# A change to a kernel

A Trainium2 kernel in raw Bass. Each change is traced through the code before it is run; then its result is given, and at the end why.

## The inputs

From the reference program:

~~~python
D_MODEL = 1024
BATCH = 1
SEQ = 1024
DEPTH = 1
DEC_BATCH = 8
DEC_SEQ = 1
PAST_LEN = 8192
PAGE_SIZE = 128
MIX_WIDTH = D_MODEL
SB_WIDTH = MIX_WIDTH // 2
SSM_WIDTH = MIX_WIDTH - SB_WIDTH
SB_HEAD_DIM = 64
SB_HEADS = SB_WIDTH // SB_HEAD_DIM
SB_BIAS_INIT = -8.0
SSM_GROUP = 16
SSM_GROUPS = SSM_WIDTH // SSM_GROUP
SSM_STATE = 64
D_FF = 2816
N_MEM = 256
X_HEADS = 4
X_HEAD_DIM = D_MODEL // X_HEADS
Q_BLOCK = 128
EPS = 1e-6
DT_MIN = 0.001
DT_MAX = 0.1
A_RE_CLIP = -1e-4
kernel_name = 'hymba_stickbreak_s5_macaron_step'
F32 = jnp.float32
~~~

The reference program's inputs, by name, type and shape:

~~~text
x_prompt: float32 [1, 1024, 1024]
x_sample: float32 [8, 1, 1024]
cache_k: float32 [1, 640, 128, 8, 64]
cache_v: float32 [1, 640, 128, 8, 64]
state_ssm_re: float32 [1, 8, 32, 64]
state_ssm_im: float32 [1, 8, 32, 64]
cache_mem_k: float32 [1, 8, 256, 4, 256]
cache_mem_v: float32 [1, 8, 256, 4, 256]
page_table: int32 [8, 64]
mem_prompt: float32 [1, 256, 1024]
g_ffn1: float32 [1, 1024]
w_ffn1_gate: float32 [1, 1024, 2816]
w_ffn1_up: float32 [1, 1024, 2816]
w_ffn1_down: float32 [1, 2816, 1024]
g_mix: float32 [1, 1024]
w_in: float32 [1, 1024, 2048]
sb_bias: float32 [1, 8]
ssm_a_re: float32 [1, 32, 64]
ssm_a_im: float32 [1, 32, 64]
ssm_log_dt: float32 [1, 32]
ssm_b_re: float32 [1, 32, 64, 16]
ssm_b_im: float32 [1, 32, 64, 16]
ssm_c_re: float32 [1, 32, 16, 64]
ssm_c_im: float32 [1, 32, 16, 64]
ssm_d: float32 [1, 512]
w_glu: float32 [1, 512, 512]
b_glu: float32 [1, 512]
g_sb_out: float32 [1, 512]
g_ssm_out: float32 [1, 512]
w_out: float32 [1, 1024, 1024]
g_xattn: float32 [1, 1024]
g_mem: float32 [1, 1024]
w_xq: float32 [1, 1024, 1024]
w_xk: float32 [1, 1024, 1024]
w_xv: float32 [1, 1024, 1024]
w_xo: float32 [1, 1024, 1024]
g_ffn2: float32 [1, 1024]
w_ffn2_gate: float32 [1, 1024, 2816]
w_ffn2_up: float32 [1, 1024, 2816]
w_ffn2_down: float32 [1, 2816, 1024]
g_final: float32 [1024]
~~~

## The kernel

This version passes the check below. Parts that the changes do not touch are left out, as marked.

~~~python
import math
from contextlib import ExitStack
import concourse.bass as bass
from concourse import mybir
from concourse.alu_op_type import AluOpType as ALU
F32 = mybir.dt.float32
F32R = mybir.dt.float32r
I32 = mybir.dt.int32
ACT = mybir.ActivationFunctionType
AX = mybir.AxisListType
ds = bass.ds
P = 128
EPS = 1e-6
KD = 8
NP = 1024
NS = 8
NT = NP + NS
D = 1024
# ... lines 19 to 21 left out
PROMPT_TILES = [(0, 512), (512, 512)]
# ... lines 23 to 26 left out
class Stream:
    def __init__(self, k, name, width=D, more=()):
        self.k, self.width = k, width
        self.slots = [k.raw[:, r] for r in range(RAW_RING)] + list(more)
        self.ring = len(self.slots)
        self.begun = name in k.landed_ahead
        self.landed = list(k.landed_ahead[name]) if self.begun else []
        self.landed += [k.sem(f"{name}_landed{r}") for r in range(len(self.landed), self.ring)]
        self.hi_done = k.sem(f"{name}_hi_done")
        self.lo_done = k.sem(f"{name}_lo_done")
# ... lines 37 to 40 left out
    def load(self, eng, n, c, src, shape=None):
        if self.begun and isinstance(n, int) and n < RAW_RING:
            return
        eng.wait_ge(self.lo_done, n + 1)
        s = self.slot(n, c)
        dst = self.slots[s][:, 0:self.width]
        if shape:
            dst = dst.rearrange("p (k m) -> p k m", k=shape)
        eng.dma_start(dst, src).then_inc(self.landed[s], 16)
# ... lines 50 to 53 left out
    def hi(self, act, n, c, turn, free=None, used=None):
        s = self.slot(n, c)
        act.wait_ge(self.landed[s], 16 * (n // self.ring + 1 if isinstance(n, int) else turn))
        if free is not None:
            act.wait_ge(free, used)
        act.activation(self.k.whi[c % W_RING][:, 0:self.width], self.slots[s][:, 0:self.width], ACT.Copy).then_inc(self.hi_done, 1)
    def lo(self, dve, n, c):
        dve.wait_ge(self.hi_done, n + 1)
        dve.tensor_tensor(self.k.wlo[c % W_RING][:, 0:self.width], self.slots[self.slot(n, c)][:, 0:self.width],
                          self.k.whi[c % W_RING][:, 0:self.width].bitcast(F32), ALU.subtract).then_inc(self.lo_done, 1)
# ... lines 64 to 80 left out
class Late:
    def __init__(self, k, name, tiles, src, gain, hi, lo, square=None, acc=None, root=None, mean=None, banks=(), blocks=KD,
                 first=1):
        self.k, self.tiles, self.src, self.gain, self.blocks, self.first_sums = k, tiles, src, gain, blocks, first
        self.has_root = root is not None
        self.hi_, self.lo_, self.square_, self.acc, self.root, self.mean_, self.banks = hi, lo, square, acc, root, mean, banks
        self.hi_done, self.lo_done, self.squared, self.added, self.summed, self.averaged, self.rooted, self.inverse = (
            k.sem(f"{name}_{s}") for s in ("hi_done", "lo_done", "squared", "added", "summed", "averaged", "rooted", "inverse"))
# ... lines 89 to 91 left out
    def count(self):
        return len(self.tiles) * self.blocks
    def hi(self, act, m):
        t, k, t0, n = self.at(m)
        act.activation(self.hi_[:, k, t0:t0 + n], self.src(k, t0, n), ACT.Copy, scale=self.gain(k)).then_inc(self.hi_done, 1)
    def lo(self, v, m):
        t, k, t0, n = self.at(m)
        v.wait_ge(self.hi_done, m + 1)
        v.scalar_tensor_tensor(out=self.lo_[:, k, t0:t0 + n], in0=self.src(k, t0, n), scalar=self.gain(k),
                               in1=self.hi_[:, k, t0:t0 + n].bitcast(F32), op0=ALU.mult, op1=ALU.subtract).then_inc(self.lo_done, 1)
    def operand(self, pe, t, k):
        pe.wait_ge(self.lo_done, t * self.blocks + k + 1)
    def squares(self, act, t):
        t0, n = self.tiles[t]
# ... lines 106 to 112 left out
    def adds(self, v, t):
# ... lines 114 to 121 left out
    def sums(self, pe, t):
        n = self.tiles[t][1]
        pe.wait_ge(self.added, (t + 1) * (self.blocks - 1))
        if t >= len(self.banks):
            pe.wait_ge(self.averaged, t - len(self.banks) + 1)
        pe.matmul(self.k.ps[self.banks[t % len(self.banks)]][:, 0:n], self.k.ones[:, :], self.acc[:, t, 0:n],
                  start=True, stop=True).then_inc(self.summed, 1)
    def roots(self, act, t):
        t0, n = self.tiles[t]
        act.wait_ge(self.summed, t + 1)
        act.activation(self.mean_[:, t, 0:n], self.k.ps[self.banks[t % len(self.banks)]][:, 0:n], ACT.Copy, scale=1.0 / (self.blocks * P),
                       bias=EPS).then_inc(self.averaged, 1)
        act.wait_ge(self.averaged, t + 1)
        act.activation(self.root[:, t0:t0 + n], self.mean_[:, t, 0:n], ACT.Abs_reciprocal_sqrt).then_inc(self.rooted, 1)
    def invert(self, v, t):
        t0, n = self.tiles[t]
# ... lines 138 to 146 left out
        t0, n = self.tiles[t]
        return self.root[:, t0:t0 + n]
class Final:
# ... lines 150 to 154 left out
    def __init__(self, k, tiles, acc, square):
        self.k, self.tiles, self.acc, self.square = k, tiles, acc, square
        self.flat = acc[:, :, :].rearrange("p t n -> p (t n)")
        self.scaled = k.place("y_T", [P, KD, NT], 0)
        self.rows = k.place("y_rows", [P, 9, D], 32.25)
        self.mean, self.root, self.step = (k.at(f"y_{n}", [P, 9]) for n in ("mean", "root", "step"))
        self.gained, self.squared, self.added, self.summed, self.averaged, self.rooted, self.inverse, self.turned, self.out_act, \
            self.out_dve, self.stored = (k.sem(f"y_{s}") for s in (
# ... lines 163 to 165 left out
    def square_of(self, act, m):
        t, k = divmod(m, KD)
        t0, n = self.tiles[t]
# ... lines 169 to 171 left out
        act.activation(self.square[:, j % 2, 0:n] if k else self.acc[:, t, 0:n], self.k.xT[:, k, t0:t0 + n], ACT.Square).then_inc(self.squared, 1)
    def gain_of(self, act, m):
        t, k = divmod(m, KD)
        t0, n = self.tiles[t]
        act.activation(self.scaled[:, k, t0:t0 + n], self.k.xT[:, k, t0:t0 + n], ACT.Copy,
                       scale=self.k.gains[:, 5, k:k + 1]).then_inc(self.gained, 1)
    def add_of(self, v, m):
# ... lines 179 to 181 left out
        if k:
# ... lines 183 to 185 left out
            v.tensor_tensor(self.acc[:, t, 0:n], self.acc[:, t, 0:n], self.square[:, j % 2, 0:n], ALU.add).then_inc(self.added, 1)
    def sums(self, pe, g):
        b, m, p = self.GROUPS[g]
        pe.wait_ge(self.added, self.TILES_BEFORE[g] * (KD - 1))
        if 0 < g < 3:
            pe.wait_ge(self.averaged, g)
        for j in range(b, b + m):
            i = pe.matmul(self.k.ps[self.SUM_BANK[g]][0:p, j:j + 1], self.flat[:, j * P:j * P + p], self.k.ones[:, 0:1], start=True, stop=True)
        i.then_inc(self.summed, 1)
    def roots(self, act, g):
        b, m, p = self.GROUPS[g]
        act.wait_ge(self.summed, g + 1)
        act.activation(self.mean[0:p, b:b + m], self.k.ps[self.SUM_BANK[g]][0:p, b:b + m], ACT.Copy, scale=1.0 / D, bias=EPS).then_inc(self.averaged, 1)
        act.wait_ge(self.averaged, g + 1)
        act.activation(self.root[0:p, b:b + m], self.mean[0:p, b:b + m], ACT.Abs_reciprocal_sqrt).then_inc(self.rooted, 1)
    def invert(self, v, g):
# ... lines 202 to 210 left out
    def turn(self, pe, b):
        p = self.rows_of(b)
        pe.wait_ge(self.gained, self.TILES_BEFORE[self.GROUP_OF[b]] * KD)
        for half in range(2):
# ... lines 215 to 220 left out
            i.then_inc(self.turned, 1)
    def out_by_act(self, act, b):
        p = self.rows_of(b)
        act.wait_ge(self.turned, 2 * b + 1)
        act.wait_ge(self.inverse, 3 * self.GROUP_OF[b] + 3)
        act.activation(self.rows[0:p, b, 0:512], self.k.ps[2 * b % self.BANKS][0:p, :], ACT.Copy, scale=self.root[0:p, b:b + 1]).then_inc(self.out_act, 1)
    def out_by_dve(self, v, b):
        p = self.rows_of(b)
        v.wait_ge(self.turned, 2 * b + 2)
# ... lines 230 to 240 left out
    def act(self, act):
        self.roots(act, 0)
        self.roots(act, 1)
        for b in range(9):
            self.out_by_act(act, b)
            if b == 3:
                self.roots(act, 2)
                self.roots(act, 3)
    def dve(self, v):
        self.invert(v, 0)
        self.invert(v, 1)
        for b in range(9):
            self.out_by_dve(v, b)
            if b == 3:
                self.invert(v, 2)
                self.invert(v, 3)
    def sp(self, sp):
        o = self.k.o
        for b in range(9):
            sp.wait_ge(self.out_act, b + 1)
            sp.wait_ge(self.out_dve, b + 1)
            dst = o["y_prompt"][b * P:(b + 1) * P, :] if b < 8 else o["y_sample"]
# ... lines 263 to 269 stand in the diff
        self.summed = k.sem(f"{name}_summed")
        self.drained = k.sem(f"{name}_drained")
        assert 6 * len(tiles) % len(banks) == 0 and (count < 12 or count % 6 >= 3)
    def bank(self, c, t):
        return self.banks[(c * len(self.tiles) + t) % len(self.banks)]
# ... lines 275 to 284 left out
    def credits_drain(self, eng):
        eng.sem_inc(self.drained, len(self.banks))
    def act(self, act, drain=None, ahead=True, beside=None):
        T = len(self.tiles)
        def hi(n, c, turn):
            self.w.hi(act, n, c, turn, self.summed, n * T + T)
        def step(n, c, turn):
            self.half = turn - 1
            if drain:
                for t, (t0, size) in enumerate(self.tiles):
                    act.wait_ge(self.summed, n * T + (t + 1 + W_RING * T))
                    drain(n, c, t, t0, size, self.bank(c, t))
            if not isinstance(n, int) or n + 3 < self.count:
                hi(n + 3, (c + 3) % 6, turn + ((c + 3) // 2 - c // 2))
            if beside:
                beside(n)
        if ahead:
            self.act_ahead(act)
        self.units(act, step)
    def weight_at(self, m):
# ... lines 305 to 311 stand in the diff
        for m in range(self.late.count()):
            if (n := self.weight_at(m)) is not None:
                self.w.hi(act, n, n, n // 2 + 1)
            self.late.hi(act, m)
        if self.late.has_root:
            for t in range(len(self.tiles)):
                self.late.squares(act, t)
# ... lines 319 to 325 stand in the diff
        self.w.lo(v, 0, 0)
        later = {self.late.count() - 4: 1, self.late.count() - 1: 2}
        for m in range(self.late.count()):
            self.late.lo(v, m)
            if m in later:
                self.w.lo(v, later[m], later[m])
        if self.late.has_root:
            for t in range(len(self.tiles)):
                self.late.adds(v, t)
    def dve(self, v, drain=None, ahead=True, beside=None):
        T = len(self.tiles)
# ... lines 337 to 343 stand in the diff
            if not isinstance(n, int) or n + 3 < self.count:
                self.w.lo(v, n + 3, (c + 3) % 6)
            if beside:
                beside(n)
        if ahead:
            self.dve_ahead(v)
        self.units(v, step)
    def pe(self, pe, beside=None):
        T = len(self.tiles)
        pe.sem_inc(self.summed, W_RING * T)
        def step(n, c, turn):
            self.w.ready(pe, n)
            for t, (t0, size) in enumerate(self.tiles):
                pe.wait_ge(self.drained, n * T + (t + 1))
# ... lines 358 to 371 stand in the diff
        self.units(pe, step)
class Timetable:
    PER_GROUP = 12
# ... lines 375 to 386 left out
        b, at = divmod(t, self.PERIOD)
# ... lines 388 to 396 left out
        b, at = divmod(t - self.VALUES - (self.PERIOD - 1), self.PERIOD)
# ... lines 398 to 406 left out
class Decode:
# ... lines 408 to 410 left out
    VR = 8
    def __init__(self, k, name):
# ... lines 413 to 438 left out
        self.sums = k.sem(f"{name}_sums")
# ... lines 440 to 446 left out
        self.stored = k.sem(f"{name}_stored")
# ... lines 448 to 463 left out
    def prepare(self, pool):
# ... lines 465 to 469 left out
        for c in range(4):
            rows = self.mask[32 * c:32 * c + 32, :]
# ... lines 472 to 569 left out
    def weigh(self, pe, n):
        b, quad = divmod(n, 16)
# ... lines 572 to 587 left out
class LastKeys:
# ... lines 589 to 594 left out
    def __init__(self, k, q, pages):
        self.k, self.q, self.pages = k, q, pages
        at = lambda name, shape, kb: k.nc.alloc_sbuf_tensor_at(name, shape, F32, offset=k.x_offset + kb * 1024)
        self.kt = at("last_kt", [P, self.KR, self.KC * 512], 0)
        self.z = at("last_z", [P, 512], 16)
        self.keys = k.a["cache_k"].rearrange("g p n -> p g n")
        self.tables_in, self.times_q, self.scored = (k.sem(f"last_{s}") for s in ("tables_in", "times_q", "scored"))
        self.k_in = [k.sem(f"last_k_in{r}") for r in range(self.KR)]
# ... lines 603 to 605 left out
    def load(self, pool, late, prepare):
# ... lines 607 to 632 left out
class LastWeights:
    PAGES = 64
    BANK = 7
    def __init__(self, k, z):
        at = lambda name, shape, kb: k.nc.alloc_sbuf_tensor_at(name, shape, F32, offset=k.x_offset + int(kb * 1024))
        self.k, self.z = k, z
        self.zb, self.e, self.later_sb = (at(f"last_{n}", [P, 512], kb) for n, kb in (("zb", 22), ("e", 24), ("later", 26)))
        self.tri, self.bias = at("last_tri", [P, P], 28), at("last_bias", [P, NS], 28.5)
        self.bias_in, self.consts, self.biased, self.kept, self.softplus_done = (
            k.sem(f"lastw_{s}") for s in ("bias_in", "consts", "biased", "kept", "softplus"))
# ... lines 643 to 669 left out
        self.sums, self.later, self.within, self.logw = (self.k.sem(f"lastw_{s}") for s in ("sums", "later", "within", "logw"))
    def page_sums(self, pe):
        pe.matmul(self.k.ps[self.BANK], self.k.ones[:, :], self.e[:, :], start=True, stop=True).then_inc(self.sums, 1)
    def later_pages(self, v):
        last = 8 * (self.PAGES - 1)
        bank = self.k.ps[self.BANK]
# ... lines 676 to 690 left out
class Values:
    VR = 16
    FIRST = Timetable.WEIGHED_HERE
    COUNT = NS - FIRST
    BANKS = (6, 7)
    def __init__(self, k, vt, w, own, mask, pages):
        self.k, self.vt, self.w, self.own, self.mask, self.pages = k, vt, w, own, mask, pages
        self.values = k.a["cache_v"].rearrange("g p n -> p g n")
        self.v_used, self.own_done, self.columns_done, self.stored, self.exped = (
            k.sem(f"late_v_{s}") for s in ("used", "own_done", "columns", "stored", "exped"))
        self.v_in = [k.sem(f"late_v_in{r}") for r in range(self.VR)]
    def last_weights(self, act):
        act.activation(self.w[:, 1], self.w[:, 1], ACT.Exp).then_inc(self.exped, 1)
    EARLY = 4
    FIRST_PAGES = range(EARLY, EARLY + VR)
    OTHERS = range(EARLY + VR, COUNT * 64)
# ... lines 707 to 710 left out
    def make_mask(pool, mask, made):
        pool.memset(mask[:, :], 1.0).then_inc(made, 1)
        for c in range(4):
            rows = mask[32 * c:32 * c + 32, :]
# ... lines 715 to 720 left out
    def load(self, eng, parity, pages):
        for n in pages[parity::2]:
            m = n - self.EARLY
            if m >= self.VR:
                eng.wait_ge(self.v_used, n // 4 - self.VR // 4 + 1)
            page = eng.value_load(self.pages[0:1, n:n + 1], min_val=0, max_val=639)
            eng.dma_start(self.vt[:, m % self.VR], self.values[:, ds(page, 1), :]).then_inc(self.v_in[m % self.VR], 16)
    def weigh(self, pe, n):
        b, quad = divmod(n, 16)
# ... lines 730 to 758 left out
class Kernel:
    def __init__(self, nc, a, o):
        self.nc, self.a, self.o = nc, a, o
        self.ctx = ExitStack()
        self.cursor = (nc.sbuf_base + 31) // 32 * 32
        self.persistent()
    def sem(self, name):
        return self.nc.alloc_semaphore(name=name)
    def at(self, name, shape, dt=F32):
# ... lines 768 to 782 left out
        self.ident = self.at("ident", [P, P])
        self.ones = self.at("ones", [P, P])
        self.gains = self.at("gains", [P, 7, KD])
        self.b_glu = self.at("b_glu", [P, 4])
        self.osT = self.at("osT", [P, 4, NS])
        self.psum = self.ctx.enter_context(nc.psum_tensor("banks", [P, 8 * 512], F32))
        self.ps = [self.psum[:, b * 512:(b + 1) * 512] for b in range(8)]
        self.arena = self.cursor
        self.ssm_angle, self.ssm_ck, self.ssm_gt, self.ssm_rot, self.ssm_early, self.ssm_states = 13, 60, 66, 210, 18, 46
# ... lines 792 to 801 left out
        self.memory_stored = self.sem("memory_stored")
        self.rows_ahead = self.sem("rows_ahead")
# ... lines 804 to 822 left out
    def samples_ahead(self):
        nc, a, o, ps, place = self.nc, self.a, self.o, self.ps, self.place
# ... lines 825 to 827 left out
        self.hhi = place("a_hhi", [P, KD, NP], 0, F32R)
        self.hlo = place("a_hlo", [P, KD, NP], 32, F32R)
# ... lines 830 to 855 left out
        rows = place("a_rows", [P, 4, P], 62)
# ... lines 857 to 887 left out
        at = {item: n for n, item in enumerate(order)}
# ... lines 889 to 901 left out
        with nc.Block() as block:
# ... lines 903 to 960 left out
            def _(act):
# ... lines 962 to 973 left out
                def take(item, *moves):
                    act.wait_ge(q["turned"], at[item] + 1)
                    for out, in_ in moves:
                        ins = act.activation(out, in_, ACT.Copy)
                    ins.then_inc(q["taken"], 1)
# ... lines 979 to 986 left out
                def squares(tb):
                    act.wait_ge(xp_in[tb % 4], 16 * (tb // 4 + 1))
                    for h in range(2):
                        m = 2 * tb + h
                        if m:
                            act.wait_ge(q["p_squared"], m)
                        act.activation(unused[:, :], xp[:, tb % 4, h * 512:(h + 1) * 512], ACT.Square,
                                       accum_out=ss[:, tb, h:h + 1]).then_inc(q["p_squared"], 1)
# ... lines 995 to 1030 left out
                def hi(m):
                    t, k = divmod(m, KD)
                    act.wait_ge(q["p_scaled"], m + 1)
                    if m == 0:
                        act.wait_ge(q["stored_ck"], 32)
                        act.wait_ge(q["stored_kernels"], 48)
                    act.activation(self.hhi[:, k, t * 512:(t + 1) * 512], scaled[:, m % 2], ACT.Copy).then_inc(q["p_hi"], 1)
# ... lines 1038 to 1254 left out
                def sums(j):
                    pe.wait_ge(q["squared"], j + 1)
                    for k in range(KD):
                        i = mm(SUMS, self.ones[:, :], sq[:, k * NS:(k + 1) * NS], start=k == 0, stop=k == KD - 1)
                    i.then_inc(q["sums"], 1)
# ... lines 1260 to 1370 left out
    def ffn1(self):
        nc, a, ps = self.nc, self.a, self.ps
        self.cursor = self.arena
        name, tiles, gate, up, down = "ffn", PROMPT_TILES, a["w_ffn1_gate"], a["w_ffn1_up"], a["w_ffn1_down"]
        T, N, GROUPS, DOWNS, DR = 2, NP, FF // 256, 2 * KD, 2
        plan = Timetable()
        hhi, hlo = self.hhi, self.hlo
        self.cursor += 2 * 4 * KD * N
        ghi = self.at(f"{name}_ghi", [P, 2, N], F32R)
# ... lines 1380 to 1382 left out
        GATE, UP = (0, 1), (2, 3)
# ... lines 1384 to 1420 left out
                def load(n):
                    if n < len(units):
                        src, parts = weight_unit(n)
                        w.load(sp, n, n % 6, src, parts)
# ... lines 1425 to 1452 left out
                def hi(n):
                    w.hi(act, n, n % 6, n // 2 + 1, *(freed(n) if n >= 3 else (None, None)))
# ... lines 1455 to 1604 left out
                unit_tile("gate", 0, 0, 0)
                unit_tile("gate", 0, 0, 1)
# ... lines 1607 to 1612 left out
                            unit_tile("gate", i + 1, 0, at - 6)
# ... lines 1614 to 1619 left out
    def seven_operands(self, name):
        H, KH = NT // 2, KD // 2
        block = KH * H * 4 / 1024
        where = {"b11": (4, 5), "t2": (6, 7), "t3": (0, 1), "t4": (2, 12), "b21": (3, 8), "t1": (9, 13), "b22": (10, 11)}
        hi = [self.place(f"{name}_{x}_hi", [P, KH, H], block * h, F32R) for x, (h, _) in where.items()]
        lo = [self.place(f"{name}_{x}_lo", [P, KH, H], block * l, F32R) for x, (_, l) in where.items()]
        sums = {x: self.place(f"{name}_{x}", [P, KH, H], block * (16 if x == "t3" else l)) for x, (_, l) in where.items()}
        return hi, lo, [sums[x] for x in where], self.place(f"{name}_acc", [P, 3, 344], 14 * block)
    def seven_ahead(self, proj, gain):
        tiles = ALL_TILES
        H, KH = NT // 2, KD // 2
        B11, T2, T3, T4, _, T1, _ = range(7)
        hi, lo, total, acc = self.seven = self.seven_operands("ffn2")
        b12 = self.place("xo_next_b12", [P, KH, H], 15 * KH * H * 4 / 1024)
        square = self.place("xo_next_square", [P, 3, 344], 14 * KH * H * 4 / 1024 + 4.03125)
# ... lines 1635 to 1638 left out
        def act(eng):
            def beside(n):
# ... lines 1641 to 1654 left out
        def dve(v):
            def beside(n):
# ... lines 1657 to 1685 left out
    def ffn_by_seven(self, name, gate, up, down, gain):
        a, ps = self.a, self.ps
        tiles = ALL_TILES
        T, N = len(tiles), NT
        GROUPS = FF // 256
        TILES_DOWN = KD * T
        H, S, KH = NT // 2, NT // 4, KD // 2
# ... lines 1693 to 1697 left out
        ghi = self.at(f"{name}_ghi", [P, 2, N], F32R)
# ... lines 1699 to 1709 left out
        late = Late(self, f"{name}_n", tiles, None, None, None, None, None, acc, root, mean, [6, 7])
        final = Final(self, tiles, y_acc, y_square)
# ... lines 1712 to 1741 left out
        with self.nc.Block() as block:
# ... lines 1743 to 1756 left out
            def _(act):
# ... lines 1758 to 1796 left out
                def operand(b, src, scale=lambda k: 1.0):
# ... lines 1798 to 1854 left out
            def _(v):
                def low(i, ph, o):
                    n = 7 * ph + o
                    v.wait_ge(w_hi, i * LOS + (n + 1))
                    ins = v.tensor_tensor(half_slot(self.wlo, n), SOURCE[o], half_slot(self.whi, n).bitcast(F32), ALU.subtract)
# ... lines 1860 to 2009 left out
            def _(pe):
# ... lines 2011 to 2030 left out
                def body(i, last):
                    first = is_first(i)
# ... lines 2033 to 2076 left out
    def project_in(self):
# ... lines 2078 to 2081 left out
        hhi = self.at("in_hhi", [P, KD, NP], F32R)
        hlo = self.at("in_hlo", [P, KD, NP], F32R)
        self.cursor = self.after_qkvu - 4 * 4096
        square, acc, mean = (self.at(f"in_{n}", [P, 2, 512]) for n in ("square", "acc", "mean"))
        root = self.place("in_root", [P, NP], 128)
        late = Late(self, "in_n", PROMPT_TILES, lambda k, t0, n: self.xT[:, k, t0:t0 + n],
                    lambda k: self.gains[:, 1, k:k + 1], hhi, hlo, square, acc, root, mean, [6, 7])
# ... lines 2089 to 2092 left out
        with nc.Block() as block:
# ... lines 2094 to 2108 left out
            def _(v):
# ... lines 2110 to 2117 left out
                def beside(n):
# ... lines 2119 to 2127 left out
    def attention(self):
        nc, a, o, ps = self.nc, self.a, self.o, self.ps
        self.cursor = self.after_qkvu
        self.oT = self.at("oT", [P, 4, NT])
# ... lines 2132 to 2141 left out
        self.late_pages = self.place("s_vpages", [1, Values.COUNT * 64], 136.5, I32)
# ... lines 2143 to 2147 left out
        self.late_mask = self.place("s_vmask", [P, 512], 45.5)
# ... lines 2149 to 2155 left out
        S = {n: self.sem(f"at_{n}") for n in names}
# ... lines 2157 to 2176 left out
        with nc.Block() as block:
# ... lines 2178 to 2231 left out
            def _(act):
# ... lines 2233 to 2253 left out
                def take(item):
                    n = number[item]
                    act.wait_ge(S["turned"], n + 1)
                    if item[0] == "rows":
# ... lines 2258 to 2262 left out
                        rows = (ktm, vtm)[which]
# ... lines 2264 to 2272 left out
                def out(s):
                    j, half = s // BLOCKS, s % BLOCKS // 4
                    act.wait_ge(S["pv"], s + 1)
                    act.activation(self.oT[:, j, half * HALF:(half + 1) * HALF], ps[6 + half], ACT.Copy).then_inc(S["out_sb"], 1)
# ... lines 2277 to 2307 left out
            def _(pe):
                def scores(s, c):
# ... lines 2310 to 2315 left out
                    for h in range(2):
                        rows = slice(h * 64, h * 64 + 64)
# ... lines 2318 to 2324 left out
                def turn(item):
                    n = number[item]
                    if n >= 2:
# ... lines 2328 to 2330 left out
                        else:
                            pe.wait_ge(S["taken"], sum(x[0] == "turn" for x in items[:n - 1]))
# ... lines 2333 to 2344 left out
                    i.then_inc(S["turned"], 1)
                def values(s):
# ... lines 2347 to 2349 left out
                    if j and qb % 4 == 0:
                        pe.wait_ge(S["out_sb"], 2 * (j - 1) + qb // 4 + 1)
                    if s == 4:
                        pe.wait_ge(last.logw, 1)
                    pe.wait_ge(S["taken"], sum(x[0] == "turn" for x in items[:number[of_step(s)[-1]] + 1]))
# ... lines 2355 to 2377 left out
    def ssm(self):
        nc, a, o, ps = self.nc, self.a, self.o, self.ps
        T, L, C, G = 16, 8, 16, 32
        XW, SW = P + 40, P + 1
        place = self.place
# ... lines 2383 to 2393 left out
        s0 = smalls[:, 304:560].rearrange("p (i b t) -> p i b t", i=2, b=NS)
        X = self.X
        t = [place(f"s_t{i}", [P, T // 2 * P], at) for i, at in enumerate((99, 103, 48, 56))]
# ... lines 2397 to 2413 stand in the diff
                 "split_lo", "gated", "scaled")
        q = {n: self.sem(f"s_{n}") for n in names}
# ... lines 2416 to 2427 stand in the diff
            def _(sp):
                sp.wait_ge(self.late_pages_in, 16)
                late_v.load(sp, 1, late_v.FIRST_PAGES)
# ... lines 2431 to 2434 left out
                        sp.dma_start(ck[i][:, th], self.ck_dram[i].rearrange("p (t k c) -> p t k c", t=T, k=L + 1)[:, th]).then_inc(q["ck_in"], 16)
                    sp.dma_start(toep[:, gh], self.toep_dram.rearrange("p (g n) -> p g n", g=G)[:, gh]).then_inc(q["toep_in"], 16)
# ... lines 2437 to 2443 stand in the diff
                for j, dst in enumerate(("ssm_re_sample", "ssm_im_sample")):
                    sp.dma_start(o[dst].rearrange("b (t x) -> (b t) x", x=P), srows[:, 2 + j]).then_inc(q["ystores"], 16)
                sp.wait_ge(late_v.v_used, 16 * Values.COUNT - 2)
# ... lines 2447 to 2454 stand in the diff
            def _(pool):
                late_v.prepare(pool)
                late_v.load(pool, 0, late_v.OTHERS)
            @block.scalar
            def _(act):
                glu.credits_drain(act)
                def take(kind, i, out, in_, func=ACT.Copy, last=True, **kw):
                    act.wait_ge(q["quad"], number(kind, i) + 1)
                    ins = act.activation(out, in_, func, **kw)
                    if last:
                        ins.then_inc(q["taken"], 1)
                def bank(kind, i):
                    return ps[number(kind, i) % 4]
# ... lines 2468 to 2480 left out
                take("final", 0, srows[:, 2:4].rearrange("p i x -> p (i x)"), bank("final", 0)[:, 2 * P:4 * P])
                for t_ in range(1, 3):
                    self.first_half.squares(act, t_)
                for i in range(EARLY, 8):
                    take_y(i)
# ... lines 2486 to 2491 stand in the diff
                    if i == 6:
                        act.wait_ge(late_v.v_used, 16 * Values.COUNT)
                        for n in range(2):
                            glu.w.hi(act, n, n, 1)
                    take("turn", i, gT[:, :, i:NP:L], bank("turn", i).rearrange("p (k n) -> p k n", k=4))
# ... lines 2497 to 2500 left out
                act.wait_ge(q["taken"], kinds["turn"] + 9)
                act.wait_ge(q["ystores"], 64)
                for t_, (t0, n) in enumerate(ALL_TILES):
# ... lines 2504 to 2516 stand in the diff
                n_v = [0]
                def step(ins):
# ... lines 2519 to 2533 left out
                H = T // 2
# ... lines 2535 to 2537 left out
                for half in range(2):
# ... lines 2539 to 2541 left out
                    v.wait_ge(q["taken"], kinds["gsum"] + (half + 1) * H)
# ... lines 2543 to 2578 left out
                for n in range(2):
                    glu.w.lo(v, n, n)
                for t_, (t0, n) in enumerate(ALL_TILES):
                    v.wait_ge(q["split_hi"], t_ + 1)
                    v.tensor_tensor(glo[:, :, t0:t0 + n], gT[:, :, t0:t0 + n], ghi[:, :, t0:t0 + n].bitcast(F32),
# ... lines 2584 to 2595 stand in the diff
                    n = number(kind, i)
                    if n >= 4:
                        pe.wait_ge(q["taken"], n - 3)
                    return ps[n % 4]
                def done(ins):
                    ins.then_inc(q["quad"], 1)
                mm, turn = pe.matmul, pe.transpose
# ... lines 2603 to 2620 left out
                for kind in ("y", "ysample"):
                    for i in range(8):
                        if kind == "y" and i == EARLY:
# ... lines 2624 to 2626 left out
                            pe.wait_ge(q["v"], self.ssm_states)
# ... lines 2628 to 2647 left out
                                ins = mm(out, s[j], ck[j][r, t_, 1:steps + 1].rearrange("p k c -> p (k c)"), start=False, stop=j == 1)
                        done(ins)
                        if kind == "y" and i == 7:
# ... lines 2651 to 2656 stand in the diff
                    b = quad("turn", l)
                    for m in range(4):
                        ins = turn(b[:, m * P:(m + 1) * P], yg[:, l, m * P:(m + 1) * P], self.ident[:, :])
                    done(ins)
                b = quad("turn", 8)
                for m in range(4):
                    ins = turn(b[:, m * NS:(m + 1) * NS], ys[:, m * P:(m + 1) * P], self.ident[0:NS, 0:NS])
                done(ins)
# ... lines 2665 to 2671 stand in the diff
        for n in shape[1:]:
            size *= n
        assert off + size <= (self.ring_end if ring else self.nc.sbuf_usable_end), name
        return self.nc.alloc_sbuf_tensor_at(name, shape, dt, offset=off)
    def memory(self):
# ... lines 2677 to 2706 stand in the diff
                proj.sp(sp)
                proj.w.next_stage(sp, 16, "mix")
                sp.wait_ge(self.x_back, 16)
                for j, (name, src) in enumerate((("mem_k_prompt", mk), ("mem_v_prompt", self.mv))):
                    sp.wait_ge(out_sb, 4 * j + 4)
# ... lines 2712 to 2723 stand in the diff
                            act.wait_ge(joined, 1)
                        halves[i].squares(act, t)
                    if n in (5, 6, 7, 8):
# ... lines 2727 to 2729 left out
                for i in range(8):
                    act.wait_ge(turned, i + 1)
                    j, b, half = i // 4, i // 2 % 2, i % 2
                    act.activation((mk, self.mv)[j][:, b, half * 512:(half + 1) * 512], ps[4 + i % 4], ACT.Copy).then_inc(out_sb, 1)
            @block.vector
# ... lines 2735 to 2741 stand in the diff
                def beside(n):
                    if n in (2, 3, 4, 5):
                        i, t = NORMS[n - 2]
                        halves[i].adds(v, t)
                    if n in (7, 8, 9, 10):
# ... lines 2747 to 2750 left out
                        for k in range(4):
                            x = half.src(k, t0, size)
                            v.tensor_tensor(x, x, half.inverse_rms(t), ALU.mult).then_inc(mixed, 1)
# ... lines 2754 to 2766 stand in the diff
                        halves[i].sums(pe, t)
                proj.pe(pe, beside)
                pe.wait_ge(proj.drained, 16 + 3)
                pe.wait_ge(halves[1].averaged, 3)
                for i in range(8):
                    j, b, half = i // 4, i // 2 % 2, i % 2
                    if i >= 4:
                        pe.wait_ge(out_sb, i - 3)
# ... lines 2775 to 2777 left out
                    ins.then_inc(turned, 1)
    def add_product(self, name, weight, hi, lo, next_stage, late=None, after=None, ahead=None):
# ... lines 2780 to 2783 left out
        with nc.Block() as block:
# ... lines 2785 to 2794 left out
            def _(v):
                proj.credits_dve(v)
                proj.credits_drain(v)
                def add(n, c, t, t0, size, bank):
                    x = self.xT[:, ds(n, 1), t0:t0 + size]
                    v.tensor_tensor(x, x, self.ps[bank][:, 0:size].rearrange("p (a n) -> p a n", a=1), ALU.add).then_inc(proj.drained, 1)
# ... lines 2801 to 2804 left out
    def mix(self):
        place = self.place
        hi = place("mix_hi", [P, KD, NT], 0, F32R)
        lo = place("mix_lo", [P, KD, NT], 81, F32R)
        late = Late(self, "mix_n", ALL_TILES, lambda k, t0, n: (self.oT, self.ossm)[k // 4][:, k % 4, t0:t0 + n],
                    lambda k: self.gains[:, 6, k:k + 1], hi, lo)
        self.add_product("mix", "w_out", hi, lo, "xq", late, lambda sp: sp.wait_ge(self.memory_stored, 32))
    def cross_queries(self):
        nc, a, place = self.nc, self.a, self.place
# ... lines 2814 to 2819 left out
        square = place("x_square", [P, 2, 344], 37.25)
        late = Late(self, "x_n", ALL_TILES, lambda k, t0, n: self.xT[:, k, t0:t0 + n],
                    lambda k: self.gains[:, 2, k:k + 1], self.xhi, self.xlo, square, acc, root, mean, [6, 7])
        proj = Project(self, "xq", KD, lambda n, c, half: a["w_xq"].rearrange("(k p) n -> p k n", p=P)[:, :, ds(n * P, P)],
                       self.xhi, self.xlo, ALL_TILES, [0, 1, 2, 3, 4, 5], late=late)
        with nc.Block() as block:
# ... lines 2826 to 2832 left out
            def _(v):
                proj.credits_dve(v)
                proj.credits_drain(v)
                def drain(n, c, t, t0, size, bank):
# ... lines 2837 to 2842 left out
    def cross(self):
        nc, a, ps, place = self.nc, self.a, self.ps, self.place
        GR, HEADS, NM, SCALE = 8, 4, 256, 1.0 / 16
# ... lines 2846 to 2850 left out
        sums = place("c_sums", [P, 2, 4], 44.8)
# ... lines 2852 to 2870 left out
        with nc.Block() as block:
            @block.sync
            def _(sp):
                def load(n):
                    if n >= 4:
                        sp.wait_ge(q["reduced"], n - 3)
                    sp.dma_start(cache[:, n % 4], a["cache_mem_k"][n].rearrange("(b p) n -> p b n", p=P)).then_inc(cache_in[n % 4], 16)
                def load_v(b):
                    sp.dma_start(values[b], a["cache_mem_v"][b].rearrange("(b p) n -> p b n", p=P)).then_inc(v_in[b], 16)
                def query(n):
                    if n >= 2:
                        sp.wait_ge(q["product"], n - 1)
                    sp.dma_start(qb[:, n % 2], self.xq_dram[n:n + 1, :].to_broadcast([P, D])).then_inc(qb_in[n % 2], 16)
# ... lines 2884 to 3108 left out
~~~

## The check

Each version is built for the chip and then run in the instruction-level simulator with its race detector on. The run must end, and the outputs must be finite and agree with the reference within bounds. A version can fail by a data race, a semaphore race, a deadlock, NaN or inf, wrong values, a read of memory that it has not written, or a refusal by the build. The simulator fills memory that was never written with NaN and refuses most reads of bytes that still belong to an earlier tile.

## Change 1, to the kernel above

~~~diff
--- before.py
+++ after.py
@@ -263,7 +263,8 @@
             sp.dma_start(dst, self.rows[0:self.rows_of(b), b]).then_inc(self.stored, 16)
         sp.wait_ge(self.stored, 16 * 9)
 class Project:
-    def __init__(self, k, name, count, src, hi, lo, tiles, banks, blocks=KD, late=None, more=(), operand=None):
+    def __init__(self, k, name, count, src, hi, lo, tiles, banks, blocks=KD, late=None, more=(), operand=None, prepared=False):
+        self.prepared = prepared
         self.k, self.count, self.src, self.hi_, self.lo_, self.late, self.operand = k, count, src, hi, lo, late, operand
         self.tiles, self.banks, self.blocks = tiles, banks, blocks
         self.w = Stream(k, name, blocks * P, more)
@@ -305,7 +306,7 @@
         at = (0, 6, 12) if self.late.count() > 15 else (0, 3, 6)
         return at.index(m) if m in at else None
     def act_ahead(self, act):
-        if not self.late:
+        if not self.late or self.prepared:
             for n in range(3):
                 self.w.hi(act, n, n, n // 2 + 1)
             return
@@ -319,7 +320,7 @@
             for t in range(len(self.tiles)):
                 self.late.roots(act, t)
     def dve_ahead(self, v):
-        if not self.late:
+        if not self.late or self.prepared:
             for n in range(3):
                 self.w.lo(v, n, n)
             return
@@ -337,7 +338,7 @@
         def step(n, c, turn):
             if drain:
                 for t, (t0, size) in enumerate(self.tiles):
-                    if self.late and self.late.has_root and n == 0:
+                    if self.late and self.late.has_root and not self.prepared and n == 0:
                         self.late.invert(v, t)
                     v.wait_ge(self.summed, n * T + (t + 1 + W_RING * T))
                     drain(n, c, t, t0, size, self.bank(c, t))
@@ -358,14 +359,14 @@
                 if self.operand and n == 0:
                     self.operand(pe, t)
                 for k in range(self.blocks):
-                    if self.late and n == 0:
+                    if self.late and not self.prepared and n == 0:
                         self.late.operand(pe, t, k)
                     i = three_passes(pe, self.k.ps[self.bank(c, t)][:, 0:size],
                                      self.k.whi[c % 3][:, k * P:(k + 1) * P], self.k.wlo[c % 3][:, k * P:(k + 1) * P],
                                      self.hi_[:, k, t0:t0 + size], self.lo_[:, k, t0:t0 + size], k == 0,
                                      k == self.blocks - 1)
                 i.then_inc(self.summed, 1)
-                if self.late and self.late.has_root and n == self.late.first_sums:
+                if self.late and self.late.has_root and not self.prepared and n == self.late.first_sums:
                     self.late.sums(pe, t)
             if beside:
                 beside(n)
@@ -2397,17 +2398,22 @@
         S = [place("s_S0", [P, T, SW], 24), nc.alloc_sbuf_tensor_at("s_S1", [P, T, SW], F32, offset=self.x_offset + 22 * 1024)]
         yg = place("s_yg", [P, L, 512], 0)
         gT = place("s_gT", [P, 4, NT], 16)
-        ghi = place("s_ghi", [P, 4, NT], 33, F32R)
+        ghi = place("s_ghi", [P, 4, NT], 97.25, F32R)
         glo = place("s_glo", [P, 4, NT], 81, F32R)
         self.ossm = place("ossm", [P, 4, NT], 125.5)
-        sig = place("s_sig", [P, 2, 344], 50)
+        sig = place("s_sig", [P, 2, 344], 113.5)
         self.first_half = Late(self, "mn0", [(0, 344), (344, 344), (688, 336)], lambda k, t0, n: self.oT[:, k, t0:t0 + n], None, None,
                                None, place("s_nsquare", [P, 3, 344], 111.1875), place("s_nacc", [P, 3, 344], 107.125),
                                place("s_nroot", [P, NT], 99), place("s_nmean", [P, 3, 344], 103.0625), [4, 5], blocks=4)
-        self.m_rows = place("m_rows", [P, 2, D], 0)
+        self.m_rows = place("m_rows", [P, 2, D], 32.125)
+        mT = place("m_T", [P, KD, 256], 48.125)
+        self.m_hi, self.m_lo = place("m_hhi", [P, KD, 256], 32.125, F32R), place("m_hlo", [P, KD, 256], 116.5, F32R)
+        self.m_late = m_late = Late(self, "m_n", [(0, 256)], lambda k, t0, n: mT[:, k, t0:t0 + n], lambda k: self.gains[:, 3, k:k + 1],
+                                    self.m_hi, self.m_lo, place("m_square", [P, 2, 256], 40.25), place("m_acc", [P, 1, 256], 61.5),
+                                    place("m_root", [P, 256], 60.5), place("m_mean", [P, 1, 256], 62.5), [6])
         vw = self.late_weights
         late_v = Values(self, place("s_vt", [P, Values.VR, 512], 0, ring=True), vw,
-                        place("s_vown", [P, Values.COUNT, 512], 56), self.late_mask, self.late_pages)
+                        place("s_vown", [P, Values.COUNT, 512], 56.25), self.late_mask, self.late_pages)
         glu = Project(self, "glu", 4, lambda n, c, half: a["w_glu"].rearrange("(k p) n -> p k n", p=P)[:, :, n * P:(n + 1) * P],
                       ghi, glo, ALL_TILES, [0, 1, 2, 3, 4, 5], blocks=4, operand=lambda pe, t: pe.wait_ge(q["split_lo"], t + 1))
         names = ("ck_in", "toep_in", "quad", "taken", "v", "ystores", "split_hi",
@@ -2416,12 +2422,14 @@
         groups_of = lambda i: slice(i // 2 * 8 + i % 2, i // 2 * 8 + 8, 2)
         quads, kinds = 0, {}
         EARLY = 4
-        for kind, n in (("gsum", 16), ("y_early", EARLY), ("final", 1), ("y_late", 8 - EARLY), ("ysample", 8), ("turn", 9)):
+        for kind, n in (("gsum", 16), ("y_early", EARLY), ("final", 1), ("y_late", 8 - EARLY), ("ysample", 4), ("memory", 4), ("ysample_late", 4), ("turn", 9)):
             kinds[kind] = quads
             quads += n
         def number(kind, i):
             if kind == "y":
                 return kinds["y_early"] + i if i < EARLY else kinds["y_late"] + i - EARLY
+            if kind == "ysample" and i >= 4:
+                return kinds["ysample_late"] + i - 4
             return kinds[kind] + i
         with nc.Block() as block:
             @block.sync
@@ -2437,7 +2445,10 @@
                 load_tables(0)
                 late_v.load(sp, 1, late_v.OTHERS[0:24])
                 load_tables(1)
-                late_v.load(sp, 1, late_v.OTHERS[24:])
+                late_v.load(sp, 1, late_v.OTHERS[24:64])
+                sp.wait_ge(q["v"], self.ssm_states)
+                sp.dma_start(self.m_rows[:, :, :], a["mem_prompt"].rearrange("(b p) n -> p b n", p=P)).then_inc(self.rows_ahead, 16)
+                late_v.load(sp, 1, late_v.OTHERS[64:])
                 sp.wait_ge(q["taken"], kinds["final"] + 1)
                 for j, dst in enumerate(("ssm_re_prompt", "ssm_im_prompt")):
                     sp.dma_start(o[dst].rearrange("g p -> (g p)").rearrange("(r x) -> r x", x=P), srows[0:T, j]).then_inc(q["ystores"], 16)
@@ -2447,8 +2458,6 @@
                 glu.sp(sp)
                 sp.wait_ge(q["taken"], kinds["turn"])
                 sp.dma_start(self.xT[:, :, :].rearrange("p k n -> p (k n)"), self.x_dram).then_inc(self.x_back, 16)
-                sp.wait_ge(q["taken"], kinds["turn"] + 9)
-                sp.dma_start(self.m_rows[:, :, :], a["mem_prompt"].rearrange("(b p) n -> p b n", p=P)).then_inc(self.rows_ahead, 16)
                 glu.w.next_stage(sp, 4, "m")
                 sp.wait_ge(q["ystores"], 64)
             @block.gpsimd
@@ -2486,6 +2495,9 @@
                 for t_ in range(3):
                     self.first_half.roots(act, t_)
                 for i in range(8):
+                    if i == 4:
+                        for j in range(4):
+                            take("memory", j, mT[:, 2 * j:2 * j + 2].rearrange("p k n -> p (k n)"), bank("memory", j))
                     take("ysample", i, ys[:, :].rearrange("p (g c) -> p g c", c=C)[:, groups_of(i)],
                          bank("ysample", i)[0:NS].rearrange("p (g n) -> p g n", g=4)[:, :, 0:C], ACT.Gelu_apprx_tanh)
                 for i in range(8):
@@ -2504,13 +2516,20 @@
                     act.activation(ghi[:, :, t0:t0 + n], gT[:, :, t0:t0 + n], ACT.Copy).then_inc(q["split_hi"], 1)
                     if t_ == 0:
                         glu.w.hi(act, 2, 2, 2)
+                for m in range(KD):
+                    m_late.hi(act, m)
+                def beside_sigmoids(n):
+                    if n == 0:
+                        m_late.squares(act, 0)
+                    if n == 2:
+                        m_late.roots(act, 0)
                 def gate(n, c, tt, t0, size, bank_):
                     m = n * 3 + tt
                     if m >= 2:
                         act.wait_ge(q["gated"], m - 1)
                     act.activation(sig[:, m % 2, 0:size], ps[bank_][:, 0:size], ACT.Sigmoid,
                                    bias=self.b_glu[:, n:n + 1]).then_inc(glu.drained, 1)
-                glu.act(act, gate, ahead=False)
+                glu.act(act, gate, ahead=False, beside=beside_sigmoids)
             @block.vector
             def _(v):
                 glu.credits_dve(v)
@@ -2584,12 +2603,21 @@
                                     ALU.subtract).then_inc(q["split_lo"], 1)
                     if t_ == 0:
                         glu.w.lo(v, 2, 2)
+                v.wait_ge(q["ystores"], 64)
+                v.wait_ge(q["taken"], kinds["turn"] + 9)
+                def beside_gate(n):
+                    if n == 0:
+                        for m in range(KD):
+                            m_late.lo(v, m)
+                        m_late.adds(v, 0)
+                    if n == 2:
+                        m_late.invert(v, 0)
                 def gated(n, c, tt_, t0, size, bank_):
                     m = n * 3 + tt_
                     v.wait_ge(glu.drained, 6 + m + 1)
                     v.tensor_tensor(self.ossm[:, n, t0:t0 + size], sig[:, m % 2, 0:size], gT[:, n, t0:t0 + size],
                                     ALU.mult).then_inc(q["gated"], 1)
-                glu.dve(v, gated, ahead=False)
+                glu.dve(v, gated, ahead=False, beside=beside_gate)
             @block.tensor
             def _(pe):
                 def quad(kind, i):
@@ -2651,6 +2679,13 @@
                             for t_ in range(3):
                                 self.first_half.sums(pe, t_)
                         weigh(2 if kind == "y" and i < EARLY else 1)
+                        if kind == "ysample" and i == 3:
+                            pe.wait_ge(self.rows_ahead, 16)
+                            for j in range(4):
+                                b = quad("memory", j)
+                                for m in range(4):
+                                    ins = turn(b[:, m * P:(m + 1) * P], self.m_rows[:, m % 2, (2 * j + m // 2) * P:(2 * j + m // 2 + 1) * P], self.ident[:, :])
+                                done(ins)
                 pe.wait_ge(q["taken"], kinds["turn"])
                 for l in range(8):
                     weigh(1)
@@ -2665,7 +2700,11 @@
                 for b in range(Values.COUNT):
                     late_v.columns(pe, b)
                 pe.wait_ge(q["taken"], kinds["turn"] + 9)
-                glu.pe(pe)
+                def sums_of_memory(n):
+                    if n == 2:
+                        pe.wait_ge(late_v.stored, Values.COUNT)
+                        m_late.sums(pe, 0)
+                glu.pe(pe, sums_of_memory)
     def place(self, name, shape, kb, dt=F32, ring=False):
         off = (self.ring_start if ring else self.arena) + int(kb * 1024) // 32 * 32
         size = 4
@@ -2677,30 +2716,23 @@
         nc, a, o, ps = self.nc, self.a, self.o, self.ps
         NM = 256
         place = self.place
-        rows = self.m_rows
-        mT = place("m_T", [P, KD, NM], 8)
-        hhi = place("m_hhi", [P, KD, NM], 16, F32R)
-        hlo = place("m_hlo", [P, KD, NM], 24, F32R)
+        hhi, hlo, late = self.m_hi, self.m_lo, self.m_late
         self.mkT = place("mkT", [P, KD, NM], 48)
-        mvT = place("m_vT", [P, KD, NM], 32)
-        mk = place("m_k", [P, 2, D], 40)
+        mvT = place("m_vT", [P, KD, NM], 16)
+        mk = place("m_k", [P, 2, D], 24)
         self.mv = place("mv", [P, 2, D], 56)
-        late = Late(self, "m_n", [(0, NM)], lambda k, t0, n: mT[:, k, t0:t0 + n], lambda k: self.gains[:, 3, k:k + 1], hhi, hlo,
-                    place("m_square", [P, 2, NM], 81), place("m_acc", [P, 1, NM], 83), place("m_root", [P, NM], 84),
-                    place("m_mean", [P, 1, NM], 85), [4], first=0)
-        square = place("mn_square", [P, 8, 344], 109)
+        square = place("mn_square", [P, 8, 344], 0)
         halves = [Late(self, "mns", [(NP, NS)], lambda k, t0, n: self.oT[:, k, t0:t0 + n], None, None, None,
-                       place("mns_square", [P, 4, NS], 120), place("mns_acc", [P, 1, NS], 120.25), place("mns_root", [P, NT], 92),
-                       place("mns_mean", [P, 1, NS], 120.5), [3], blocks=4),
+                       place("mns_square", [P, 4, NS], 15), place("mns_acc", [P, 1, NS], 15.25), place("mns_root", [P, NT], 92),
+                       place("mns_mean", [P, 1, NS], 15.5), [3], blocks=4),
                   Late(self, "mn1", ALL_TILES, lambda k, t0, n: self.ossm[:, k, t0:t0 + n], None, None, None, square,
                        place("mn_acc", [P, 3, 344], 100.25), place("mn_root", [P, NT], 96.125),
                        place("mn_mean", [P, 3, 344], 104.5), [5, 6, 7], blocks=4)]
         NORMS = [(1, 0), (1, 1), (1, 2), (0, 0)]
         view = lambda n: a[n].rearrange("(k p) n -> p k n", p=P)
         proj = Project(self, "m", 16, lambda n, c, half: view(("w_xk", "w_xv")[c % 2])[:, :, ds(half * P, P)],
-                       hhi, hlo, [(0, NM)], [0, 1, 2], late=late, more=[place(f"m_raw{i}", [P, D], 64 + 0 * i)[:, :] for i in range(0)] + [place(f"m_raw{i}", [P, D], at)[:, :] for i, at in enumerate((121, 86.5))])
-        mT_ps, mT_sb, turned, out_sb, joined, mixed = (
-            self.sem(f"m_{n}") for n in ("T_ps", "T_sb", "turned", "out_sb", "joined", "mixed"))
+                       hhi, hlo, [(0, NM)], [0, 1, 2], late=late, prepared=True, more=[place(f"m_raw{i}", [P, D], 64 + 0 * i)[:, :] for i in range(0)] + [place(f"m_raw{i}", [P, D], at)[:, :] for i, at in enumerate((11, 86.5))])
+        turned, out_sb, joined, mixed = (self.sem(f"m_{n}") for n in ("turned", "out_sb", "joined", "mixed"))
         with nc.Block() as block:
             @block.sync
             def _(sp):
@@ -2712,12 +2744,9 @@
                     sp.dma_start(o[name].rearrange("(b p) n -> p b n", p=P), src[:, :, :]).then_inc(self.memory_stored, 16)
             @block.scalar
             def _(act):
-                act.activation(self.oT[:, :, NP:NT], self.osT[:, :, :], ACT.Copy).then_inc(joined, 1)
-                for i in range(4):
-                    act.wait_ge(mT_ps, i + 1)
-                    act.activation(mT[:, 2 * i:2 * i + 2].rearrange("p k n -> p (k n)"), ps[4 + i], ACT.Copy).then_inc(mT_sb, 1)
-                act.wait_ge(mT_sb, 4)
                 def beside(n):
+                    if n == 0:
+                        act.activation(self.oT[:, :, NP:NT], self.osT[:, :, :], ACT.Copy).then_inc(joined, 1)
                     if n in (1, 2, 3, 4):
                         i, t = NORMS[n - 1]
                         if i == 0:
@@ -2735,7 +2764,6 @@
             def _(v):
                 proj.credits_dve(v)
                 proj.credits_drain(v)
-                v.wait_ge(mT_sb, 4)
                 def drain(n, c, t, t0, size, bank):
                     dst = (self.mkT, mvT)[n % 2]
                     v.tensor_tensor(dst[:, n // 2, :], ps[bank][:, 0:size], late.inverse_rms(0), ALU.mult).then_inc(proj.drained, 1)
@@ -2754,13 +2782,6 @@
                 proj.dve(v, drain, beside=beside)
             @block.tensor
             def _(pe):
-                pe.wait_ge(self.rows_ahead, 16)
-                for i in range(4):
-                    for m in range(4):
-                        k, b = 2 * i + m // 2, m % 2
-                        j = pe.transpose(ps[4 + i][:, m * P:(m + 1) * P], rows[:, b, k * P:(k + 1) * P], self.ident[:, :])
-                    j.then_inc(mT_ps, 1)
-                pe.wait_ge(mT_sb, 4)
                 def beside(n):
                     if n in (5, 6, 7, 8):
                         i, t = NORMS[n - 5]
~~~

### Trace

1. The diff, hunk by hunk.
- `Project` gains `prepared`. It skips late hi/lo, squares, adds, roots, `invert`, `operand` and `late.sums`.
- `ssm` places: `s_ghi` moves from 33 to 97.25 and `s_sig` from 50 to 113.5. `m_rows` moves from 0 to 32.125. New are `m_T`, `m_hhi`, `m_hlo`, `m_square`, `m_acc`, `m_root`, `m_mean` and bank 6. `s_vown` moves to 56.25.
- Quads: ysample is split 4 + 4, with 4 "memory" quads between.
- SP: the `m_rows` load moves up, after `OTHERS[24:64]` and `q["v"]`.
- ACT: takes into `mT`, `m_late.hi`, squares and roots beside the sigmoids.
- DVE: two waits, then lo, adds and invert beside the gate.
- PE: 16 transposes, and `sums_of_memory`.
- `memory`: `m_vT` moves to 16, `m_k` from 40 to 24, `mn_square` to 0, `mns_square`, `mns_acc` and `mns_mean` to about 15, and a raw slot from 121 to 11. The local transposes and their waits go.

2. Is the quad numbering consistent? The order is ysample 0-3, memory 0-3, ysample_late 0-3, turn. PE issues the memory quads after `kind == "ysample" and i == 3`. ACT takes them at `if i == 4`, before ysample 4. Both sides use the same order, and `quad` waits `taken >= n - 3`, so each bank of four is emptied first. `kinds["turn"]` grows by 4 and all waits use it by name. Consistent.

3. Do the transposes land correctly? Quad j, m: block `2*j + m // 2`, row half `m % 2`, into columns m*128. ACT writes `mT[:, 2j:2j+2]` as (k n) with n = 256, so column m*128 is k = m//2, half m%2. This is the same mapping as in the removed code. PE reads `m_rows` after `rows_ahead >= 16`.

4. Can `sp.wait_ge(q["v"], self.ssm_states)` or the page loads hang? The last page in `OTHERS[24:64]` on parity 1 is n = 83, which needs `v_used >= 83//4 - 4 + 1 = 17`. PE then waits `rows_ahead` after the weighs of y (4*2 + 4 = 12) and of ysample 0-3 (4), which is 16 from the printed calls. `v_used` must reach 16*COUNT. With COUNT = 2 (which fits `m_root` at 60.5 behind `s_vown` at 56.25) that is 32, while the printed calls give 12 + 8 + 8 = 28. At least four more weighs sit in lines that are left out, some possibly before y. Whether the seventeenth falls before the memory quads cannot be seen, so this stays an open risk.

5. `s_ghi` now covers 97.25 to 113.375. `s_nroot` is 99 to 103.03, `s_nmean` from 103.06, `s_nacc` 107.125 to 111.16 and `s_nsquare` from 111.19. Is DVE's read of the root ordered before ACT writes `ghi`? ACT waits `taken >= kinds["turn"] + 9`, its own count, and `ystores >= 64`, DMAs. Lines 2497 to 2500 and the DVE lines that bump `scaled` are left out, so a wait on `scaled` may exist. Undecided.

6. `m_late` in the glu phase. ACT writes `m_hi` at 32.125 to 40.125 over `m_rows`. PE's transposes have finished, since ACT took those quads. `mT` is written by ACT and then read by ACT as `hi`. Is ACT's own write complete? The `taken >= kinds["turn"] + 9` wait counts past the memory takes. DVE takes the same wait before `m_late.lo`, which closes its read.

7. Cycle among squares, adds, sums and roots? ACT at step 0 squares after its gates; DVE at step 0 adds after its gated products. ACT's step 0 gates need `summed` from PE and `gated` from earlier products of the same step. PE's `m_late.sums` at n = 2 waits `added >= 7`, met in DVE step 0. ACT roots at n = 2 need `summed`, which PE gives before step 3. DVE inverts at n = 2. No cycle. Bank 6 is used by `Values`; PE waits `late_v.stored >= COUNT` first, and glu uses banks 0-5.

8. `memory` with `prepared=True`. Its drain reads `late.inverse_rms(0)`, root at 60.5 to 61.5. `self.mv` at 56 to 64 is written only after PE's `proj.drained, 16 + 3`, so all 16 drains are past. `m_vT` 16-24, `m_k` 24-32 and `m_hi` from 32.125 are disjoint. `mn_square` is 8*344*4 = 11008 bytes, 0 to 10.75, then the raw slot 11-15 and `mns_square` at 15. No overlap inside the block.

9. What follows `m_k` at its new place? SP ends the block with `sp.wait_ge(out_sb, 4*j + 4)` and `sp.dma_start(o[name]..., src[:, :, :]).then_inc(self.memory_stored, 16)`. The next line is `@block.scalar`: no wait for completion. The wait is handed to the next phase: `self.add_product("mix", ..., lambda sp: sp.wait_ge(self.memory_stored, 32))`, on the sync engine.

10. What does mix write? `hi = place("mix_hi", [P, KD, NT], 0, F32R)`: 8*1032*4 = 33024 bytes, 0 to 32.25 KiB. `m_k` now spans 24576 to 32768. Before, `m_k` at 40 to 48 and `mv` at 56 to 64 lay clear of it, and `mix_lo` starts at 81. ACT in `act_ahead` (mix has `late`, `prepared` false): m = 0 to 5 write k = 0 to 5, tile 0. m = 5 starts at byte 20640 and ends at 22016, below 24576. m = 6 starts at 24768 and ends at 26144, inside `m_k`.

11. Does anything order ACT's m = 6 after the `mem_k_prompt` store? `Late.hi` has no wait. `w.hi` for n = 0 and n = 1 (at m = 0 and 6) waits `landed`, whose transfers were begun in `memory` by `next_stage(sp, 16, "mix")`, before the stores. A block boundary lines up engines, not SP's transfers in flight: the handed-on wait exists because the stores can outlive the block. The Trainium skill's DMA page says only the full completion increment shows that a transfer is done, and that one queue does not order two DMAs. An SP-only wait does not hold ACT. The setup lines of `add_product` are left out, but the wait is visibly an `sp` callable.

12. Finding: the 1 MiB read of `m_k` for `mem_k_prompt` is unordered against ACT's write of `mix_hi` k = 6 and 7 (and the tail of k = 5 in later tiles). Removing the transposes at the head of `memory` adds no ordering there.

13. Ranking: the mix overlap follows from printed placements and printed waits, and a race detector sees it without unlucky timing. The `s_ghi` overlap in step 5 would be the same class and earlier. The page-load hang in step 4 depends on unseen weighs. The forecast is a data race, most firmly on `m_k` against `mix_hi`.

Verdict before the run: it fails with a data race (chance of passing: 14 in 100).

### Result

The version failed with a data race.

~~~text
RaceCondition: Single-core race (core 0)
WRITE(mix_hi_29757) without proper synchronization with prior op READ(m_k_28970) that updates memory_stored to 16, but this WRITE only waited on memory_stored >= 0. The prior op is SDMA packets on HWDGE queue of SP (qSPDynamicHW) engines 0,1,2,3,4,5,6,7,8,9,10,11,12,13,14,15 (#797 on engine 0).
Prior Instruction I-29019 :  SP DMACopy wait:S[m_out_sb]>=4 out=[dt.float32@out_mem_k_prompt_dram_set:[[1024, 128], [131072, 2], [1, 1024]]] in=[dt.float32@m_k_28970_set:[[2048, 128], [1024, 2], [1, 1024]]] queue=qSPDynamicHW mode=Copy oob_is_err=True cce_op=AluOpType.bypass single_packet=False ant_dge_precooked=True  update:S[memory_stored]+=16
Current Instruction I-29791 : ACT Activation out=[dt.float32r@mix_hi_29757_set+6192:[[8256, 128], [1, 344]]] in=[dt.float32@ossm_25705_set+2064:[[4128, 128], [1, 344]], 0, dt.float32@gains_59_set+54:[[56, 128], [1, 1]], 0] func=ActivationFunctionType.Copy  update:S[mix_n_hi_done]++1
~~~

## Trying a fix

Steps 10 to 12 found this fault: offset +6192 in mix_hi is 6192 * 4 = 24768 bytes, `Late.hi` at m = 6, inside `m_k`. Returning `m_k` to 40 clears `mix_hi`; its 128 bytes shared with `m_hi` are dead by then.

~~~diff
--- before.py
+++ after.py
@@ -2720,5 +2720,5 @@
         self.mkT = place("mkT", [P, KD, NM], 48)
         mvT = place("m_vT", [P, KD, NM], 16)
-        mk = place("m_k", [P, 2, D], 24)
+        mk = place("m_k", [P, 2, D], 40)
         self.mv = place("mv", [P, 2, D], 56)
         square = place("mn_square", [P, 8, 344], 0)
~~~

At 40 to 48 KiB the store's source lies above `mix_hi`, which ends at 32.25, and meets `mkT` only at its edge. ACT writes `m_k` after `turned`, and PE transposes only after `proj.drained, 16 + 3`, so the last reads of `m_hi` up to 40.125 come first. `m_square` at 40.25 is dead since the previous block. A later phase could still hide another overlap, but mix's wait for `memory_stored` covers this store as before. Chance of passing: 85 in 100.

The patched version passed the check.

The run confirms that nothing else fails in the check once `m_k` lies at 40; the patched version was not run on a chip. The patch cures the fault by placement and adds no wait. It gives up only the new place of `m_k`, whose return to 40 undoes that one line; the early transposes and `prepared` stay.

## Why change 1 failed

The deciding rule, from the Trainium skill's DMA page, is that only the full completion increment shows a transfer finished. In the kernel before the change no wait on ACT protected the store: `m_k` at 40 to 48 lay clear of `mix_hi` and `mix_lo`. On a chip the store could send mix data to `mem_k_prompt`, depending on timing; not run.

The trace in hindsight. The forecast was right, by the right cause; steps 9 to 11 decided it.

Step 12 is false in at least one detail: "the tail of k = 5 in later tiles". With tiles of 344 columns, only the third (bytes 23392 to 24768) reaches 24576; the second ends at 23392.

Step 4 (hang) and step 5 (`s_ghi` over `s_nroot` and its neighbours) rested on left-out lines. The patched version keeps both arrangements and passes, so neither doubt is a fault that the check sees. The count of two for `Values.COUNT` in step 4 was inferred from space, not from a printed `WEIGHED_HERE`.

To carry over. When a buffer that an outgoing DMA reads is moved, compare its new bytes with every write that can come before the DMA has finished. Each write that overlaps must be ordered after the DMA's read, for example by a wait for the DMA's full count on the writing engine or through another engine that made that wait; a wait on SP that orders nothing on the writing engine is not enough.
